# A change to a kernel

A Trainium2 kernel in raw Bass. Each change is traced through the code before it is run; then its result is given, and at the end why.

## The inputs

From the reference program:

~~~python
D_MODEL = 1024
BATCH = 1
SEQ = 1024
DEPTH = 1
CHUNK = 64
HEAD_DIM = 64
HEAD_UNIT = D_MODEL // (4 * HEAD_DIM)
SB_HEADS = HEAD_UNIT
DIFF_HEADS = HEAD_UNIT
CA_HEADS = HEAD_UNIT
SB_WIDTH = SB_HEADS * HEAD_DIM
DIFF_WIDTH = DIFF_HEADS * 2 * HEAD_DIM
CA_WIDTH = CA_HEADS * HEAD_DIM
MIX_WIDTH = SB_WIDTH + DIFF_WIDTH + CA_WIDTH
QKV_WIDTH = 3 * MIX_WIDTH
Q_BLOCK = 128
CA_LEFT_CHUNKS = 8
CA_BAND = (CA_LEFT_CHUNKS + 1) * CHUNK
CA_REL_CLIP = 128
T5_BUCKETS = 32
T5_MAX_DIST = 256
N_GROUPS = 4
EXPERTS_PER_GROUP = 8
N_EXPERTS = N_GROUPS * EXPERTS_PER_GROUP
TOP_K_INNER = 2
D_EXPERT = 512
MOE_BLOCK = 128
EPS = 1e-6
kernel_name = "hybrid_sb_diff_chunk_hmoe"
_drawn_inputs = setup_inputs
def setup_inputs(seed: int = 0) -> dict:
    key = jax.random.key(seed)
    ks = jax.random.split(key, 20)
    f32 = jnp.float32
    def nrm(k, shape, scale):
        return jax.random.normal(k, shape, f32) * scale
    return {
        'x': nrm(ks[0], (BATCH, SEQ, D_MODEL), 1.0),
        't5_bias': nrm(ks[1], (T5_BUCKETS, DIFF_HEADS), 0.1),
        'attn_norm': 1.0 + nrm(ks[2], (DEPTH, D_MODEL), 0.02),
        'w_in': nrm(ks[3], (DEPTH, D_MODEL, QKV_WIDTH), D_MODEL ** -0.5),
        'diff_qk_norm': 1.0 + nrm(ks[4], (DEPTH, 2, HEAD_DIM), 0.02),
        'diff_lambda': nrm(ks[5], (DEPTH, 4, HEAD_DIM), 0.1),
        'diff_subln': 1.0 + nrm(ks[6], (DEPTH, 2 * HEAD_DIM), 0.02),
        'ca_qk_norm': 1.0 + nrm(ks[7], (DEPTH, 2, HEAD_DIM), 0.02),
        'ca_rel_bias': nrm(ks[8], (DEPTH, 2 * CA_REL_CLIP + 1, CA_HEADS), 0.1),
        'w_out': nrm(ks[9], (DEPTH, MIX_WIDTH, D_MODEL), MIX_WIDTH ** -0.5),
        'ffn_norm': 1.0 + nrm(ks[10], (DEPTH, D_MODEL), 0.02),
        'router_group_w': nrm(ks[11], (DEPTH, D_MODEL, N_GROUPS), D_MODEL ** -0.5),
        'router_group_b': nrm(ks[12], (DEPTH, N_GROUPS), 0.01),
        'router_expert_w': nrm(ks[13], (DEPTH, D_MODEL, N_EXPERTS), D_MODEL ** -0.5),
        'router_expert_b': nrm(ks[14], (DEPTH, N_EXPERTS), 0.01),
        'expert_w_gate': nrm(ks[15], (DEPTH, N_EXPERTS, D_MODEL, D_EXPERT), D_MODEL ** -0.5),
        'expert_w_up': nrm(ks[16], (DEPTH, N_EXPERTS, D_MODEL, D_EXPERT), D_MODEL ** -0.5),
        'expert_w_down': nrm(ks[17], (DEPTH, N_EXPERTS, D_EXPERT, D_MODEL), D_EXPERT ** -0.5),
    }
def setup_inputs(seed=0):
    import zlib
    import numpy as np
    out = dict(_drawn_inputs(seed))
    spreads = {}
    factors = {'ca_qk_norm': 8.0,
     'ca_rel_bias': 20.58,
     'router_group_b': 12.213,
     'router_expert_b': 15.423,
     'diff_subln': 3.133,
     'ffn_norm': 3.533}
    for name, (base, spread) in spreads.items():
        noise = np.random.default_rng([zlib.crc32(name.encode()), seed]).standard_normal(out[name].shape)
        drawn = base * np.exp(spread * noise) if base else spread * noise
        out[name] = __import__('jax').numpy.asarray(drawn.astype(out[name].dtype))
    for name, factor in factors.items():
        out[name] = (out[name] * factor).astype(out[name].dtype)
    return out
~~~

## The kernel

This version passes the check below. Parts that the changes do not touch are left out, as marked.

~~~python
import math
from contextlib import ExitStack
import numpy as np
import concourse.bass as bass
from concourse import mybir
ALU = mybir.AluOpType
ACT = mybir.ActivationFunctionType
AX = mybir.AxisListType
F32 = mybir.dt.float32
BF16 = mybir.dt.bfloat16
I32 = mybir.dt.int32
U32 = mybir.dt.uint32
P = 128
BANK = 512
EPS = 1e-6
# ... lines 16 to 24 left out
def t5_runs(lo, hi):
    half = T5_BUCKETS // 2
    exact = half // 2
    runs = []
    for rel in range(lo, hi):
# ... lines 30 to 32 left out
        else:
            b = exact + int(np.float32(np.log(np.float32(n / exact))) / np.float32(math.log(T5_MAX_DIST / exact))
                            * np.float32(half - exact))
            b = min(b, half - 1)
        b += half if rel > 0 else 0
# ... lines 38 to 42 left out
def hybrid_block(nc, x, t5_bias, attn_norm, w_in, diff_qk_norm, diff_lambda, diff_subln, ca_qk_norm,
                 ca_rel_bias, w_out, ffn_norm, group_w, group_b, expert_w, expert_b, w_gate, w_up, w_down, out):
    _, S, D = x.shape
    QKV = w_in.shape[2]
    NE, _, DE = w_gate.shape[1:]
    NG = group_w.shape[2]
    EG = NE // NG
    T = S // P
    KD = D // P
    KE = DE // P
    CH = QKV // BANK
    NR = NG + NE
    NB = NE + TOP * S // P
    SBW = D // 4
# ... lines 57 to 68 left out
    f_rows = nc.dram_tensor("f_rows", [S, D], F32).ap()
    y_rows = nc.dram_tensor("y_rows", [TOP * S, D], F32).ap()
    with ExitStack() as ctx:
# ... lines 72 to 75 left out
        arena = sb("arena", [P, 49152])
# ... lines 77 to 87 left out
        x_all = part(16384, T, D)
        aT = part(24576, KD, S)
        merged = part(24576, T, D)
        w_in_ring = part(32768, 2, KD, BANK)
        a_buf = part(40960, 2, D)
        norm_junk = part(43008, D)
# ... lines 94 to 101 left out
        pt_sb = part(38912, 2, BANK)
        work = part(40960, 6, S)
        squares = part(47104, 2, T, P)
        w_out_sb = part(0, KD, D)
        h2 = part(32768, T, D)
        m_stage = part(22528, 2, D)
        mT = part(40960, 2, KD, P)
        f_buf = part(43008, 2, D)
        fT = part(45056, KD, P)
        out_junk = part(46080, D)
        gu_ring = part(0, 2, KD, 2 * DE)
        gu_first = part(8192, KD, 2 * DE)
        dn_ring = part(2 * KD * 2 * DE, 3, KE, D)
        xg = part(40960, D)
# ... lines 116 to 119 left out
        y_sb = part(44544, D)
# ... lines 121 to 128 left out
        logits = part(47616, T, NR)
        y_tiles = part(0, T, TOP, D)
        ident = sb("ident", [P, P])
        attn_gain = sb("attn_gain", [P, D])
# ... lines 133 to 138 left out
        mhalf = sb("mhalf", [P, 2 * T * 2])
        ss = sb("ss", [P, T])
        ms = sb("ms", [P, T])
        rstd = sb("rstd", [P, T])
# ... lines 143 to 154 left out
        w_r = sb("w_r", [P, KD, NR])
        b_r = sb("b_r", [P, NR])
# ... lines 157 to 199 left out
        psum = ctx.enter_context(nc.psum_tensor("psum", [P, 8, BANK], F32))
# ... lines 201 to 218 left out
        def attention_sems(kind):
            names = ["squared", "qk_ms_ready", "qk_rstd_ready", "staged", "q_tp", "k_tp", "qT_ready",
# ... lines 221 to 233 left out
        SBS, DFS, CAS = attention_sems("sb"), attention_sems("df"), attention_sems("ca")
        s_wout = sem("s_wout"); s_x_again = sem("s_x_again")
        c_stage = sem("c_stage"); c_tp = sem("c_tp"); c_mT_act = sem("c_mT_act"); c_mT_dve = sem("c_mT_dve")
        c_acc = sem("c_acc"); c_h2 = sem("c_h2"); c_sq = sem("c_sq"); c_ms = sem("c_ms"); c_rstd = sem("c_rstd")
        c_f = sem("c_f"); c_fsaved = sem("c_fsaved"); c_ftp = sem("c_ftp")
        c_fT_act = sem("c_fT_act"); c_fT_dve = sem("c_fT_dve"); c_lg = sem("c_lg"); c_logits = sem("c_logits")
# ... lines 240 to 250 left out
        class Plan:
            def __init__(self, kind, s, q, k, v, o, pairs):
                self.kind, self.s, self.q, self.k, self.v, self.o, self.pairs = kind, s, q, k, v, o, pairs
# ... lines 254 to 268 left out
        CA = Plan("ca", CAS, CA_Q, CA_K, CA_V, CA_O, CA_PAIRS)
        def cols(first, p, width=P, step=P):
            return bass.ds(p * step + first, width)
        def wait_alone(eng, semaphore, value):
            eng.wait_ge(semaphore, value)
            eng.sem_inc(s_waits_met, 1)
# ... lines 275 to 281 left out
        def _(sp):
            for i in range(4):
                sp.dma_start(x_all[:, i, :], x_rows[i * P:(i + 1) * P, :]).then_inc(s_x[i], 16)
            sp.dma_start(attn_gain[:, :], attn_norm.to_broadcast([P, D])).then_inc(s_gain, 16)
# ... lines 286 to 289 left out
            for j in range(2):
                sp.dma_start(w_in_ring[:, j, :, :], w_in_tiles[:, :, j * BANK:(j + 1) * BANK]).then_inc(w_landed[j], 16)
            with sp.Fori(1, CH // 2) as i:
                for j in range(2):
                    sp.wait_ge(acc_ready, i * 2 * T + (j - 1) * T)
                    sp.dma_start(w_in_ring[:, j, :, :], w_in_tiles[:, :, bass.ds(i * 2 * BANK + j * BANK, BANK)]) \
                        .then_inc(w_landed[j], 16)
            def bias_loads(a, line, width, tiles):
                with sp.Fori(0, a.pairs) as p:
                    sp.wait_ge(a.s["z_read"], p * a.units + 2)
                    for m in range(tiles):
                        src = bass.AP(line.tensor, (p * tiles + m) * line.shape[1], [[1, P], [1, width]])
                        sp.dma_start(bias_tiles[:, m, 0:width], src).then_inc(a.s["bias_landed"], 16)
            sp.wait_ge(n_a, T)
            sp.dma_start(attn_gain[:, :], ffn_norm.to_broadcast([P, D])).then_inc(s_gain, 16)
            sp.wait_ge(s_lines_out, 32)
            sp.wait_ge(acc_act, 2 + CH * T // 2)
            sp.wait_ge(acc_dve, 2 + CH * T // 2)
            bias_loads(DF, t5_line, S, 1)
            sp.wait_ge(DFS["merged_ready"], DF_PAIRS * DF.results)
            bias_loads(CA, ca_line, CA_W, 2)
            sp.wait_ge(CAS["o_read"], 2 + CA.pairs * CA.results)
            sp.wait_ge(CAS["staged"], 2 * (CA.pairs + 1))
            sp.dma_start(w_out_sb, w_out[0].rearrange("(k p) n -> p k n", p=P)).then_inc(s_wout, 16)
            for j in range(2):
                half = T // 2 * P
                sp.dma_start(h2[:, j * (T // 2):(j + 1) * (T // 2), :],
                             x_rows[j * half:(j + 1) * half, :].rearrange("(t p) d -> p t d", p=P)).then_inc(s_x_again, 16)
            sp.dma_start(gu_first[:, :, 0:DE], w_gate[0, 0].rearrange("(k p) n -> p k n", p=P)).then_inc(gate_landed, 16)
# ... lines 319 to 325 stand in the diff
                slot = (b + 1) % 2
                sp.wait_ge(xg_landed, b * 16 + 16)
                wait_alone(sp, u_ready, b)
                sp.wait_ge(gate_landed, b * 16)
                sp.dma_start(gu_ring[:, slot, :, 0:DE], w_gate[0, e, :, :].rearrange("(k p) n -> p k n", p=P)) \
                    .then_inc(gate_landed, 16)
                sp.wait_ge(up_landed, b * 16)
                sp.dma_start(gu_ring[:, slot, :, DE:2 * DE], w_up[0, e, :, :].rearrange("(k p) n -> p k n", p=P)) \
                    .then_inc(up_landed, 16)
                sp.wait_ge(y_ready, b * 2)
                sp.wait_ge(down_landed, b * 16)
                sp.dma_start(dn_ring[:, b % 3, :, :], w_down[0, e, :, :].rearrange("(k p) n -> p k n", p=P)) \
                    .then_inc(down_landed, 16)
            sp.wait_ge(y_stored, last_b * 16 + 16)
            sp.wait_ge(y_ready, last_b * 2 + 6)
            y_t = y_rows.rearrange("(t c p) d -> p t c d", p=P, c=TOP)
            for i in range(4):
                sp.dma_start(y_tiles[:, i, :, :], y_t[:, i, :, :]).then_inc(s_y[i], 16)
            for i in range(4):
                sp.wait_ge(s_y[i], 48)
                sp.dma_start(y_tiles[:, 4 + i, :, :], y_t[:, 4 + i, :, :]).then_inc(s_y[i], 16)
            out_t = out[0].rearrange("(t p) d -> t p d", p=P)
            for t in range(T):
                sp.wait_ge(f_out, t + 1)
                sp.dma_start(out_t[t], h2[:, t, :]).then_inc(out_stored, 16)
            sp.wait_ge(out_stored, 16 * T)
        @block.tensor
        def _(pe):
# ... lines 354 to 359 stand in the diff
            def transpose_tile(src, first_bank):
                for k in range(KD):
                    last = pe.transpose(psum[:, first_bank + k // 4, (k % 4) * P:(k % 4 + 1) * P],
                                        src[:, k * P:(k + 1) * P], ident[:, :])
                return last
            with pe.Fori(0, T // 2) as i:
                for j in range(2):
                    pe.wait_ge(n_a, i * 2 + (j + 1))
                    pe.wait_ge(n_aT_act, i * 2 + (j + 1))
                    pe.wait_ge(n_aT_dve, i * 2 + (j + 1))
                    transpose_tile(a_buf[:, j, :], 2 * j).then_inc(n_tp, 1)
            with pe.Fori(0, CH // 2) as i:
                for j in range(2):
                    pe.wait_ge(w_landed[j], i * 16 + 16)
                    for t in range(T):
                        pe.wait_ge(n_aT_act, 2 + t + 1)
# ... lines 376 to 381 left out
            def transpose_qk(a, p):
                pe.wait_ge(a.s["staged"], p * 2 + 2)
# ... lines 384 to 391 left out
            def logits_of(a, p, u):
# ... lines 393 to 396 left out
                for c in range(0, n * P, BANK):
                    w = min(BANK, n * P - c)
                    last = pe.matmul(psum[:, 2 * m + c // BANK, 0:w], qT[rows, t * P:(t + 1) * P],
# ... lines 400 to 426 left out
            with pe.Fori(0, SB.pairs) as p:
# ... lines 428 to 434 left out
            pe.wait_ge(SBS["o_read"], 2 + SB.pairs * SB.results)
            with pe.Fori(0, DF.pairs) as p:
# ... lines 437 to 442 left out
                        logits_of(DF, p, 2 * s + 1)
                    if s >= 2:
                        result_of(DF, p, s - 2)
            pe.wait_ge(DFS["merged_ready"], DF.pairs * DF.results)
            with pe.Fori(0, CA.pairs) as p:
                transpose_qk(CA, p)
                for s in range(CA.units + 2):
                    if s >= 2:
                        transpose_weights(CA, p, s - 2, work[:, (s - 2) % 4, :])
                    if s < CA.units:
                        logits_of(CA, p, s)
                    if s >= 2:
                        result_of(CA, p, s - 2)
            pe.wait_ge(CAS["o_read"], 2 + CA.pairs * CA.results)
            def merged_tile(i, j):
# ... lines 458 to 477 stand in the diff
                for k in range(KD):
# ... lines 479 to 490 stand in the diff
            for t in range(T - 1):
                later = T - 1 - t
                rhs = bass.AP(hot_sum[:, t, :].tensor, t * NE, [[T * NE, P], [0, later], [1, NE]])
                pe.matmul(ranks[:, t + 1:T, :], ones_b[:, :], rhs, start=(t == 0), stop=False, skip_group_check=True)
            pe.matmul(ranks, tri[:, :], hot_sum[:, :, :], start=False, stop=True, skip_group_check=True)
            for t in range(T):
                last = pe.matmul(psum[:, 1, 0:NE], ones_b[:, :], hot_sum[:, t, :], start=(t == 0), stop=(t == T - 1))
            last.then_inc(r_counted, 1)
            pe.wait_ge(r_vals, 1)
            n = 0
            for t in range(T):
                for c in range(TOP):
                    last = pe.matmul(psum[:, 2, 0:3 * NB], pos_hot[:, c, t, :],
                                     blk_vals[:, c, t, :, :].rearrange("p a b -> p (a b)"),
                                     start=(n == 0), stop=(n == TOP * T - 1))
# ... lines 506 to 528 left out
            def down(b, slot):
# ... lines 530 to 533 left out
                for n in range(2):
                    for k in range(KE):
                        last = pe.matmul(psum[:, 2 + n, :], hT[:, k, :], dn_ring[:, slot, k, n * BANK:(n + 1) * BANK],
# ... lines 537 to 543 left out
            with pe.Fori(1, last_b + 1) as b:
# ... lines 545 to 551 left out
        def _(act):
            act.sem_inc(n_aT_act, 2)
            act.sem_inc(n_sq, 1)
            act.sem_inc(c_sq, 1)
            act.sem_inc(acc_act, 2)
            for a in (SB, DF, CA):
                act.sem_inc(a.s["pt_sb0"], 1)
            act.sem_inc(SBS["o_read"], 2)
            act.sem_inc(c_mT_act, 1)
            act.sem_inc(y_act, 1)
# ... lines 562 to 568 left out
            for half in range(2):
                for n, gain in enumerate((diff_qk_norm, ca_qk_norm)):
                    act.dma_start(qk_gain[HEAD * half:HEAD * (half + 1), 2 * n:2 * n + 2],
# ... lines 572 to 574 left out
            act.dma_start(w_r[:, :, NG:NR], expert_w[0].rearrange("(k p) n -> p k n", p=P)).then_inc(s_const, 16)
            act.dma_start(b_r[:, 0:NG], group_b.to_broadcast([P, NG])).then_inc(s_const, 16)
            act.dma_start(b_r[:, NG:NR], expert_b.to_broadcast([P, NE])).then_inc(s_const, 16)
            def copy_half(dst, src, done):
                act.copy(dst, src).then_inc(done, 1)
            with act.Fori(0, T // 4) as i:
                for j in range(4):
                    act.wait_ge(s_x[j], i * 16 + 16)
                    act.wait_ge(n_sq, i * 4 + (j + 1))
                    act.activation(norm_junk, x_all[:, bass.ds(i * 4 + j, 1), :].rearrange("p a b -> p (a b)"), ACT.Square,
                                   accum_out=ss[:, bass.ds(i * 4 + j, 1)]).then_inc(n_sq, 1)
            with act.Fori(0, T // 2) as i:
                for j in range(2):
                    act.wait_ge(n_tp, i * 2 + (j + 1))
                    act.copy(aT[:, 0:4, bass.ds(i * 2 * P + j * P, P)],
# ... lines 590 to 595 left out
            with act.Fori(0, CH) as i:
                for t in range(0, T, 2):
                    act.wait_ge(acc_ready, i * T + (t + 1))
                    act.copy(proj[:, t, bass.ds(i * BANK, BANK)], psum[:, 4 + t % 4, :]).then_inc(acc_act, 1)
            def copy_kT(a, p, gain):
                act.wait_ge(a.s["k_tp"], p + 1)
                for c in range(2):
                    act.activation(kT[:, c * BANK:(c + 1) * BANK], psum[:, 2 + c, :], ACT.Copy, scale=gain) \
                        .then_inc(a.s["kT_ready"], 1)
            def copy_pt0(a, p, r):
# ... lines 606 to 608 left out
                act.copy(pt_sb[:, 0, 0:w], psum[:, 4, 0:w]).then_inc(a.s["pt_sb0"], 1)
            def squares_of(a, p):
                for n, first in enumerate((a.q, a.k)):
                    act.wait_ge(a.s["qk_ms_ready"], p * 2 + 1)
                    act.activation(squares[:, n, :, :], proj[:, :, cols(first, p)], ACT.Square) \
                        .then_inc(a.s["squared"], 1)
            def exp_rows(a, p, u, slot, stat, m):
# ... lines 616 to 618 left out
                act.activation(work[:, slot, 0:w], work[:, slot, 0:w], ACT.Exp, bias=low[:, stat, m:m + 1], scale=-1.0,
                               accum_out=total[:, stat, m:m + 1]).then_inc(a.s["summed" if a.kind == "df" else "p_ready"], 1)
# ... lines 621 to 634 left out
            def sb_merge(p, r):
                act.wait_ge(SBS["o_ready"], p * SB.results + (r + 1))
                act.copy(merged[:, r // 2, cols(SB_O + HEAD * (r % 2), p, HEAD)], psum[:, 6 + r % 2, 0:HEAD]) \
# ... lines 638 to 640 left out
            with act.Fori(0, SB.pairs) as p:
# ... lines 642 to 651 left out
            act.wait_ge(SBS["o_read"], 2 + SB.pairs * SB.results)
            act.preload_act_table_set("exp_and_others")
            squares_of(DF, 0)
            with act.Fori(0, DF.pairs) as p:
# ... lines 656 to 658 left out
                        copy_pt0(DF, p, s - 2)
                    if s < T:
                        for m in range(2):
                            exp_rows(DF, p, 2 * s + m, 2 * (s % 3) + m, s % 4, m)
                    if s == 2:
                        squares_of(DF, p + 1)
            act.wait_ge(DFS["merged_ready"], DF.pairs * DF.results)
            squares_of(CA, 0)
            with act.Fori(0, CA.pairs) as p:
                copy_kT(CA, p, qk_gain[:, 3:4])
                for s in range(CA.units + 2):
                    if s >= 2:
                        copy_pt0(CA, p, s - 2)
                    if s < CA.units:
                        exp_rows(CA, p, s, s % 4, s % 4, 0)
# ... lines 674 to 692 stand in the diff
            act.activation(e_sec[:, :], e_gap[:, :], ACT.Exp).then_inc(r_esec, 1)
            def copy_xT(b):
                act.wait_ge(x_tp, b + 1)
                act.copy(xT[:, 0:4, :], psum[:, 4, :].rearrange("p (a b) -> p a b", a=4)).then_inc(xT_act, 1)
            def silu_of(b):
                act.wait_ge(g_ready, b + 1)
                act.activation(silu, psum[:, 0, :], ACT.Silu).then_inc(silu_ready, 1)
            def copy_hT(b):
                act.wait_ge(h_tp, b + 1)
                act.copy(hT, psum[:, 6, :].rearrange("p (a b) -> p a b", a=KE)).then_inc(hT_ready, 1)
            def copy_y(b, first=False):
                act.wait_ge(y_ready, b * 2 + 5)
                if not first:
                    act.wait_ge(y_stored, b * 16)
                act.copy(y_sb[:, 0:BANK], psum[:, 2, :]).then_inc(y_act, 1)
# ... lines 708 to 718 left out
            with act.Fori(1, last_b) as b:
# ... lines 720 to 723 left out
        def _(dve):
            dve.sem_inc(n_aT_dve, 2)
            dve.sem_inc(acc_dve, 2)
            for a in (SB, DF, CA):
                dve.sem_inc(a.s["pt_sb1"], 1)
                dve.sem_inc(a.s["z_read"], 2)
            for a in (DF, CA):
                dve.sem_inc(a.s["o_read"], 2)
                dve.sem_inc(a.s["qk_ms_ready"], 2)
            dve.sem_inc(c_mT_dve, 1)
            dve.sem_inc(c_h2, 2)
            dve.sem_inc(c_logits, 1)
            dve.sem_inc(y_dve, 1)
            dve.memset(ones[:, :], 1.0)
            dve.memset(mhalf[:, :], -0.5).then_inc(s_dve_const, 1)
            dve.wait_ge(s_gain, 16)
            for t in range(T):
                dve.wait_ge(n_sq, t + 2)
                dve.tensor_scalar(ms[:, t:t + 1], ss[:, t:t + 1], 1.0 / D, EPS, ALU.mult, ALU.add).then_inc(n_ms, 1)
# ... lines 743 to 745 left out
                dve.scalar_tensor_tensor(a_buf[:, t % 2, :], x_all[:, t, :], rstd[:, t:t + 1], attn_gain[:, :],
                                         ALU.mult, ALU.mult).then_inc(n_a, 1)
# ... lines 748 to 756 left out
            for n in range(2):
                if n:
                    dve.wait_ge(s_lam_sum, n)
                dve.tensor_tensor_reduce(out=lam_junk[:, :], in0=lam_in[:, 2 * n * HEAD:(2 * n + 1) * HEAD],
                                         in1=lam_in[:, (2 * n + 1) * HEAD:(2 * n + 2) * HEAD], scale=1.0, scalar=0.0,
                                         op0=ALU.mult, op1=ALU.add, accum_out=lam_sum[:, n:n + 1]).then_inc(s_lam_sum, 1)
# ... lines 763 to 766 left out
            for c in (0, 2):
                dve.tensor_scalar(qk_gain[:, c:c + 1], qk_gain[:, c:c + 1], SCALE, None, ALU.mult).then_inc(s_lam, 1)
            dve.tensor_scalar(subln[:, :], subln[:, :], 1.0 - LAM_INIT, None, ALU.mult).then_inc(s_lam, 1)
            with dve.Fori(0, CH) as i:
                for t in range(1, T, 2):
                    dve.wait_ge(acc_ready, i * T + (t + 1))
                    dve.tensor_copy(proj[:, t, bass.ds(i * BANK, BANK)], psum[:, 4 + t % 4, :]).then_inc(acc_dve, 1)
            dve.wait_ge(s_lam, 5)
            def copy_qT(a, p, gain):
                dve.wait_ge(a.s["q_tp"], p + 1)
                for c in range(2):
                    dve.tensor_scalar(qT[:, c * BANK:(c + 1) * BANK], psum[:, c, :], gain, None, ALU.mult) \
# ... lines 779 to 786 left out
            def mean_squares(a, p):
                dve.wait_ge(a.s["squared"], p * 2 + 2)
                dve.tensor_reduce(qk_ss[:, :, :].rearrange("p n g -> p (n g)"),
                                  squares.rearrange("p n t (h d) -> p (n t h) d", h=2), AX.X, ALU.add) \
                    .then_inc(a.s["qk_ms_ready"], 1)
                dve.wait_ge(a.s["qk_ms_ready"], p * 2 + 3)
                dve.tensor_scalar(qk_ms[:, :, :], qk_ss[:, :, :], 1.0 / HEAD, EPS, ALU.mult, ALU.add) \
                    .then_inc(a.s["qk_ms_ready"], 1)
            def biased(a, p, u, slot, stat, m, tile):
# ... lines 796 to 799 left out
                dve.tensor_tensor_reduce(out=work[:, slot, 0:w], in0=banks(2 * (u % 2), 2)[:, 0:w],
                                         in1=bias_tiles[:, tile, 0:w][:, ::-1], scale=-1.0, scalar=-LOWEST,
                                         op0=ALU.add, op1=ALU.min, accum_out=low[:, stat, m:m + 1]) \
# ... lines 803 to 810 left out
            def sb_softplus(p, u):
                w, buf = SB.keys(u // 2)[1] * P, u % 2
                dve.wait_ge(SBS["lp_ready"], p * SB.units + (u + 1))
                dve.scalar_tensor_tensor(work[:, 2 + buf, 0:w], banks(2 * buf, 2)[:, 0:w], 0.0, work[:, 2 + buf, 0:w],
                                         ALU.max, ALU.add).then_inc(SBS["sp_ready"], 1)
            def sb_exponent(p, u):
                w, buf = SB.keys(u // 2)[1] * P, u % 2
                dve.wait_ge(SBS["sp_masked"], p * SB.units + (u + 1))
                dve.tensor_tensor_scan(work[:, 4 + buf, 0:w][:, ::-1], ones[:, 0:1].to_broadcast([P, w]),
                                       work[:, 2 + buf, 0:w][:, ::-1], 0.0, ALU.mult, ALU.add).then_inc(SBS["scanned"], 1)
# ... lines 821 to 823 left out
            with dve.Fori(0, SB.pairs) as p:
# ... lines 825 to 832 left out
            def df_mix(p, t):
# ... lines 834 to 837 left out
                dve.tensor_scalar(mix[:, st:st + 1], inv[:, st, 1:2], total[:, st, 0:1], neg_lam[:, :], ALU.mult,
                                  ALU.mult).then_inc(DFS["inverse"], 1)
                w, buf = (t + 1) * P, 2 * (t % 3)
                dve.wait_ge(DFS["inverse"], p * 2 * T + (2 * t + 2))
                dve.scalar_tensor_tensor(work[:, buf, 0:w], work[:, buf + 1, 0:w], mix[:, st:st + 1], work[:, buf, 0:w],
                                         ALU.mult, ALU.add).then_inc(DFS["p_ready"], 1)
            def df_result(p, t):
                dve.wait_ge(DFS["o_ready"], p * T + (t + 1))
                dve.tensor_scalar(yd[:, t % 2, :], psum[:, 6 + t % 2, 0:P], inv[:, t % 4, 0:1], None, ALU.mult) \
                    .then_inc(DFS["o_read"], 1)
                dve.wait_ge(DFS["o_read"], p * T + (t + 3))
                dve.tensor_tensor_reduce(out=yd_junk[:, :], in0=yd[:, t % 2, :], in1=yd[:, t % 2, :], scale=1.0,
                                         scalar=0.0, op0=ALU.mult, op1=ALU.add,
                                         accum_out=yd_ss[:, t % 2:t % 2 + 1]).then_inc(DFS["yd_ss_ready"], 1)
                dve.wait_ge(DFS["yd_ss_ready"], p * T + (t + 1))
                dve.tensor_scalar(yd_ms[:, t % 2:t % 2 + 1], yd_ss[:, t % 2:t % 2 + 1], 1.0 / P, EPS, ALU.mult,
                                  ALU.add).then_inc(DFS["yd_ms_ready"], 1)
            def df_merge(p, t):
                dve.wait_ge(DFS["yd_rstd_ready"], p * T + (t + 1))
                dve.scalar_tensor_tensor(merged[:, t, cols(DF_O, p)], yd[:, t % 2, :], yd_rstd[:, t % 2:t % 2 + 1],
                                         subln[:, :], ALU.mult, ALU.mult).then_inc(DFS["merged_ready"], 1)
            dve.wait_ge(SBS["o_read"], 2 + SB.pairs * SB.results)
            mean_squares(DF, 0)
            with dve.Fori(0, DF.pairs) as p:
# ... lines 862 to 879 left out
            dve.wait_ge(DFS["merged_ready"], DF.pairs * DF.results)
            mean_squares(CA, 0)
            with dve.Fori(0, CA.pairs) as p:
                copy_qT(CA, p, qk_gain[:, 2:3])
                mask_bias(CA, p, 2)
                dve.wait_ge(CAS["bias_ready"], p + 1)
                for s in range(CA.units + 3):
# ... lines 887 to 891 left out
                    if 1 <= s <= CA.units:
                        dve.wait_ge(CAS["p_ready"], p * CA.units + s)
                        dve.reciprocal(inv[:, (s - 1) % 4, 0:1], total[:, (s - 1) % 4, 0:1]).then_inc(CAS["inverse"], 1)
                    if s == 5:
                        mean_squares(CA, p + 1)
                    if s >= 3:
                        r = s - 3
                        dve.wait_ge(CAS["o_ready"], p * CA.results + (r + 1))
                        dve.wait_ge(CAS["inverse"], p * CA.results + (r + 1))
                        dve.tensor_scalar(merged[:, r // 2, cols(CA_O + HEAD * (r % 2), p, HEAD)],
                                          psum[:, 6 + r % 2, 0:HEAD], inv[:, r % 4, 0:1], None, ALU.mult) \
                            .then_inc(CAS["o_read"], 1)
            def row(tensor, i, j):
                return tensor[:, bass.ds(i * 2 + j, 1), :].rearrange("p a b -> p (a b)")
            dve.wait_ge(CAS["o_read"], 2 + CA.pairs * CA.results)
# ... lines 907 to 933 stand in the diff
                    ins.then_inc(told, 1)
                    dve.wait_ge(told, 1)
                else:
                    steps[0] += 1
                    ins.then_inc(r_dve, 1)
                    dve.wait_ge(r_dve, steps[0])
            def over(ap, axis, n):
                dims = [list(d) for d in ap.ap]
                return bass.AP(ap.tensor, ap.offset, dims[:1 + axis] + [[0, n]] + dims[1 + axis:])
            dve.wait_ge(c_logits, T + 1)
            step(dve.memset(g8[:, :, :], LOWEST))
            step(dve.tensor_copy(g8[:, :, 0:NG], logits[:, :, 0:NG]))
            for t in range(T):
                last = dve.max(g_top[:, t, :], g8[:, t, :])
            step(last)
            for t in range(T):
                last = dve.max_index(g_idx[:, t, :], g_top[:, t, :], g8[:, t, :])
            step(last)
            step(dve.tensor_tensor(g_exp[:, :, :], logits[:, :, 0:NG], over(g_top[:, :, 0], 1, NG), ALU.subtract), r_gexp_in)
            step(dve.tensor_copy(g_sel[:, :], g_idx[:, :, 0]))
            step(dve.tensor_tensor(g_hot[:, :, :], over(iota_f[:, 0:NG], 0, T), over(g_sel[:, :], 1, NG), ALU.is_equal))
            step(dve.tensor_tensor(e_all[:, :, :, :], logits[:, :, NG:NR].rearrange("p t (g e) -> p t g e", g=NG),
                                   over(g_hot[:, :, :], 2, EG), ALU.mult))
            step(dve.tensor_reduce(e8[:, :, :], e_all[:, :, :, :].rearrange("p t g e -> p t e g"), AX.X, ALU.add))
# ... lines 958 to 965 left out
            step(dve.scalar_tensor_tensor(eid[:, :, :], over(g_sel[:, :], 1, TOP), float(EG), e_idf[:, :, :], ALU.mult,
                                          ALU.add))
# ... lines 968 to 970 left out
            step(dve.tensor_tensor(hot_sum[:, :, :], hot[:, 0, :, :], hot[:, 1, :, :], ALU.add), r_hot)
            dve.wait_ge(r_gexp, 1)
            step(dve.tensor_reduce(g_sum[:, :], g_exp[:, :, :], AX.X, ALU.add))
            step(dve.reciprocal(g_w[:, :], g_sum[:, :]))
            dve.wait_ge(r_esec, 1)
            step(dve.tensor_scalar(e_den[:, :], e_sec[:, :], 1.0, None, ALU.add))
            step(dve.reciprocal(e_inv[:, :], e_den[:, :]))
            step(dve.tensor_tensor(gates[:, :, 0], g_w[:, :], e_inv[:, :], ALU.mult))
            step(dve.tensor_tensor(gates[:, :, 1], gates[:, :, 0], e_sec[:, :], ALU.mult))
            dve.wait_ge(r_counted, 1)
            step(dve.tensor_scalar(cnt_i[:, :], psum[:, 1, 0:NE], float(P - 1), None, ALU.add))
            step(dve.tensor_scalar(cnt_i[:, :], cnt_i[:, :], 7, None, ALU.arith_shift_right))
            step(dve.tensor_scalar(nblk[:, :], cnt_i[:, :], 1.0, None, ALU.max))
            step(dve.tensor_tensor_scan(blk_end[:, :], ones[:, 0:1].to_broadcast([P, NE]), nblk[:, :], 0.0, ALU.mult,
                                        ALU.add))
            step(dve.tensor_tensor(blk_start[:, :], blk_end[:, :], nblk[:, :], ALU.subtract))
            ranks = psum[:, 0, 0:T * NE].rearrange("p (t e) -> p t e", t=T)
            for c in range(TOP):
                step(dve.tensor_tensor(picked[:, c, :, :], ranks, hot[:, c, :, :], ALU.mult))
            step(dve.tensor_reduce(rank[:, :, :], picked[:, :, :, :], AX.X, ALU.add))
            for c in range(TOP):
                step(dve.tensor_tensor(picked[:, c, :, :], over(blk_start[:, :], 0, T), hot[:, c, :, :], ALU.mult))
            step(dve.tensor_reduce(first_blk[:, :, :], picked[:, :, :, :], AX.X, ALU.add))
# ... lines 994 to 998 left out
            step(dve.tensor_tensor(blk[:, :, :], first_blk[:, :, :], hi_f[:, :, :], ALU.add))
            for c in range(TOP):
# ... lines 1001 to 1004 left out
                step(dve.tensor_scalar(blk_vals[:, c, :, 0, :], blk_hot[:, c, :, :], part_id[:, 0:1], None, ALU.mult))
                step(dve.tensor_tensor(blk_vals[:, c, :, 1, :], blk_hot[:, c, :, :], over(tile_id[:, :], 1, NB), ALU.mult))
                step(dve.tensor_scalar(blk_vals[:, c, :, 2, :], blk_hot[:, c, :, :], float(c), None, ALU.mult))
            step(dve.tensor_scalar(last_i[0:1, 0:1], blk_end[0:1, NE - 1:NE], 1.0, None, ALU.subtract), r_vals)
            step(dve.tensor_tensor(be_cmp[:, :, :], over(blk_end[0:1, :], 0, NB), over(iota_f[0:1, 0:NB], 1, NE), ALU.is_le))
            step(dve.tensor_reduce(be_f[:, :], be_cmp[:, :, :], AX.X, ALU.add))
# ... lines 1011 to 1013 left out
            step(dve.tensor_scalar(empty[:, :], told[:, 0, :], 0.0, 65536.0, ALU.is_equal, ALU.mult))
            step(dve.scalar_tensor_tensor(empty[:, :], told[:, 0, :], 1.0, empty[:, :], ALU.subtract, ALU.add))
            step(dve.scalar_tensor_tensor(row_f[:, 0, :], told[:, 1, :], float(P), empty[:, :], ALU.mult, ALU.add))
            step(dve.scalar_tensor_tensor(row_f[:, 1, :], told[:, 1, :], float(P), row_f[:, 0, :], ALU.mult, ALU.add))
            step(dve.scalar_tensor_tensor(row_f[:, 1, :], told[:, 2, :], float(P), row_f[:, 1, :], ALU.mult, ALU.add))
# ... lines 1019 to 1022 left out
            def hidden(b):
                dve.wait_ge(u_ready, b + 2)
                dve.wait_ge(silu_ready, b + 1)
                dve.tensor_tensor(hid, silu, psum[:, 1, :], ALU.mult).then_inc(h_ready, 1)
            def copy_y(b, first=False):
# ... lines 1028 to 1030 left out
                dve.tensor_copy(y_sb[:, BANK:2 * BANK], psum[:, 3, :]).then_inc(y_dve, 1)
# ... lines 1032 to 1041 left out
            with dve.Fori(1, last_b) as b:
                block_of(b)
            copy_y(last_b)
            for t in range(T):
                dve.wait_ge(s_y[t % 4], 16 * (t // 4 + 3))
                dve.scalar_tensor_tensor(h2[:, t, :], y_tiles[:, t, 0, :], gates[:, t, 0:1], h2[:, t, :], ALU.mult,
                                         ALU.add).then_inc(f_part, 1)
                dve.wait_ge(f_part, t + 1)
                dve.scalar_tensor_tensor(h2[:, t, :], y_tiles[:, t, 1, :], gates[:, t, 1:2], h2[:, t, :], ALU.mult,
                                         ALU.add).then_inc(f_out, 1)
        @block.gpsimd
        def _(pool):
            pool.sem_inc(c_fsaved, 32)
# ... lines 1055 to 1059 left out
            for t in range(T):
                pool.wait_ge(n_ms, t + 1)
                pool.tensor_tensor(rstd[:, t:t + 1], ms[:, t:t + 1], mhalf[:, 0:1], ALU.pow).then_inc(n_rstd, 1)
# ... lines 1063 to 1066 left out
            for lo, hi, bucket in t5_runs(-(S - 1), P):
                run = t5_sb[:, P - hi:P - lo]
                last = pool.tensor_scalar(run, run, lines_in[:, bucket:bucket + 1], None, ALU.add)
            last.then_inc(s_lines, 1)
            near = P + CLIP
            pool.tensor_scalar(ca_sb[:, near:CA_LINE], ca_sb[:, near:CA_LINE], lines_in[:, T5_BUCKETS:T5_BUCKETS + 1],
                               None, ALU.add)
# ... lines 1074 to 1082 left out
            def stage_plain(a, p):
                for first, stage in ((a.q, q_stage), (a.k, k_stage)):
                    pool.tensor_copy(stage, proj[:, :, cols(first, p)]).then_inc(a.s["staged"], 1)
            def root_mean_squares(a, p):
                pool.wait_ge(a.s["qk_ms_ready"], p * 2 + 4)
                pool.tensor_tensor(qk_rstd[:, :, :], qk_ms[:, :, :], mhalf[:, :].rearrange("p (a b) -> p a b", a=2),
                                   ALU.pow).then_inc(a.s["qk_rstd_ready"], 1)
            def stage_normed(a, p, part_no):
# ... lines 1091 to 1095 left out
                last = pool.tensor_tensor(stage[:, :, h * HEAD:(h + 1) * HEAD], proj[:, :, cols(first + h * HEAD, p, HEAD)],
                                          bass.AP(r.tensor, r.offset, [*[list(d) for d in r.ap], [0, HEAD]]), ALU.mult)
                if h == 1:
                    last.then_inc(a.s["staged"], 1)
# ... lines 1100 to 1107 left out
            with pool.Fori(0, SB.pairs) as p:
# ... lines 1109 to 1116 left out
            pool.wait_ge(SBS["o_read"], 2 + SB.pairs * SB.results)
# ... lines 1118 to 1120 left out
            with pool.Fori(0, DF.pairs) as p:
                for s in range(T + 4):
                    if 3 <= s < T + 3:
                        t = s - 3
                        pool.wait_ge(DFS["yd_ms_ready"], p * T + (t + 1))
                        pool.tensor_tensor(yd_rstd[:, t % 2:t % 2 + 1], yd_ms[:, t % 2:t % 2 + 1], mhalf[:, 0:1],
                                           ALU.pow).then_inc(DFS["yd_rstd_ready"], 1)
                    if s == 3:
                        pool.wait_ge(DFS["k_tp"], p + 1)
                        root_mean_squares(DF, p + 1)
                    if 4 <= s < 8:
                        stage_normed(DF, p + 1, s - 4)
            pool.wait_ge(DFS["merged_ready"], DF.pairs * DF.results)
            root_mean_squares(CA, 0)
            for n in range(4):
                stage_normed(CA, 0, n)
            with pool.Fori(0, CA.pairs) as p:
                pool.wait_ge(CAS["k_tp"], p + 1)
                root_mean_squares(CA, p + 1)
# ... lines 1140 to 1153 stand in the diff
            pool.wait_ge(xg_zero, 1)
            pool.wait_ge(c_fsaved, 16 * T + 32)
            def gather(b):
                pool.tensor_copy(tok_col[:, :], row_i[:, 0, bass.ds(b, 1)]).then_inc(tok_ready, 1)
                wait_alone(pool, tok_ready, b + 1)
                pool.indirect_dma_start(out=xg, out_offset=None, in_=f_rows,
                                        in_offset=bass.IndirectOffsetOnAxis(ap=tok_col[:, 0:1], axis=0),
                                        bounds_check=S - 1, oob_is_err=False).then_inc(xg_landed, 16)
            def scatter(b):
                pool.wait_ge(y_act, b + 2)
                pool.wait_ge(y_dve, b + 2)
                pool.tensor_copy(row_col[:, :], row_i[:, 1, bass.ds(b, 1)]).then_inc(row_ready, 1)
                wait_alone(pool, row_ready, b + 1)
                pool.indirect_dma_start(out=y_rows, out_offset=bass.IndirectOffsetOnAxis(ap=row_col[:, 0:1], axis=0),
                                        in_=y_sb, in_offset=None, bounds_check=TOP * S - 1,
# ... lines 1169 to 1173 left out
            with pool.Fori(1, last_b + 1) as b:
# ... lines 1175 to 1200 left out
~~~

## The check

Each version is built for the chip and then run in the instruction-level simulator with its race detector on. The run must end, and the outputs must be finite and agree with the reference within bounds. A version can fail by a data race, a semaphore race, a deadlock, NaN or inf, wrong values, a read of memory that it has not written, or a refusal by the build. The simulator fills memory that was never written with NaN and refuses most reads of bytes that still belong to an earlier tile.

## Change 1, to the kernel above

~~~diff
--- before.py
+++ after.py
@@ -319,7 +319,7 @@
             sp.dma_start(gu_first[:, :, DE:2 * DE], w_up[0, 0].rearrange("(k p) n -> p k n", p=P)).then_inc(up_landed, 16)
             sp.dma_start(dn_ring[:, 0, :, :], w_down[0, 0].rearrange("(k p) n -> p k n", p=P)).then_inc(down_landed, 16)
             sp.wait_ge(r_idx, 1)
-            sp.wait_ge(c_acc, 2 * T)
+            sp.wait_ge(c_acc, 4 + 2 * T)
             last_b = sp.value_load(last_i[0:1, 0:1], min_val=NE - 1, max_val=NB - 2)
             with sp.Fori(1, last_b + 1) as b:
                 e = sp.value_load(be_i[0:1, bass.ds(b, 1)], min_val=0, max_val=NE - 1)
@@ -354,6 +354,7 @@
             for a in (SB, DF, CA):
                 for g in range(2):
                     pe.sem_inc(a.s[f"pt{g}"], a.group_no(g, 0)[1])
+            pe.sem_inc(c_acc, 4)
             pe.sem_inc(u_ready, 1)
             pe.sem_inc(y_ready, 4)
             pe.wait_ge(s_ident, 2)
@@ -458,20 +459,20 @@
                 pe.wait_ge(c_stage, i * 2 + (j + 1))
                 pe.wait_ge(c_mT_act, i * 2 + (j + 1))
                 pe.wait_ge(c_mT_dve, i * 2 + (j + 1))
-                transpose_tile(m_stage[:, j, :], 0).then_inc(c_tp, 1)
+                transpose_tile(m_stage[:, j % 2, :], 0).then_inc(c_tp, 1)
             def out_tile(i, j):
                 pe.wait_ge(c_mT_act, i * 2 + (j + 2))
                 pe.wait_ge(c_mT_dve, i * 2 + (j + 2))
                 for n in range(2):
                     pe.wait_ge(c_h2, i * 4 + (2 * j + n + 1))
                     for k in range(KD):
-                        last = pe.matmul(psum[:, 2 + n, :], mT[:, j, k, :], w_out_sb[:, k, n * BANK:(n + 1) * BANK],
+                        last = pe.matmul(psum[:, 2 + n, :], mT[:, j % 2, k, :], w_out_sb[:, k, n * BANK:(n + 1) * BANK],
                                          start=(k == 0), stop=(k == KD - 1))
                     last.then_inc(c_acc, 1)
             def f_tile(i, j):
                 pe.wait_ge(c_f, i * 2 + (j + 1))
                 pe.wait_ge(c_logits, i * 2 + (j + 1))
-                transpose_tile(f_buf[:, j, :], 4).then_inc(c_ftp, 1)
+                transpose_tile(f_buf[:, j % 2, :], 4).then_inc(c_ftp, 1)
             def router_tile(i, j):
                 pe.wait_ge(c_fT_act, i * 2 + (j + 1))
                 pe.wait_ge(c_fT_dve, i * 2 + (j + 1))
@@ -479,12 +480,19 @@
                     last = pe.matmul(psum[:, 6, 0:NR], fT[:, k, :], w_r[:, k, :], start=(k == 0), stop=(k == KD - 1))
                 last.then_inc(c_lg, 1)
             pe.wait_ge(s_wout, 16)
-            with pe.Fori(0, T // 2) as i:
-                for j in range(2):
-                    merged_tile(i, j)
+            merged_tile(0, 0)
+            merged_tile(0, 1)
+            out_tile(0, 0)
+            with pe.Fori(0, T // 2 - 1) as i:
+                for j in (1, 2):
+                    merged_tile(i, j + 1)
                     out_tile(i, j)
-                    f_tile(i, j)
-                    router_tile(i, j)
+                    f_tile(i, j - 1)
+                    router_tile(i, j - 1)
+            out_tile(T // 2 - 1, 1)
+            for j in range(2):
+                f_tile(T // 2 - 1, j)
+                router_tile(T // 2 - 1, j)
             pe.wait_ge(r_hot, 1)
             pe.wait_ge(s_pool_const, 1)
             ranks = psum[:, 0, 0:T * NE].rearrange("p (t e) -> p t e", t=T)
@@ -674,19 +682,36 @@
                     if s == 4:
                         squares_of(CA, p + 1)
             act.wait_ge(CAS["o_read"], 2 + CA.pairs * CA.results)
-            with act.Fori(0, T // 2) as i:
-                for j in range(2):
-                    act.wait_ge(c_tp, i * 2 + (j + 1))
-                    act.copy(mT[:, j, 0:4, :], psum[:, 0, :].rearrange("p (a b) -> p a b", a=4)).then_inc(c_mT_act, 1)
-                    act.wait_ge(c_h2, i * 4 + (2 * j + 4))
-                    act.wait_ge(c_sq, i * 2 + (j + 1))
-                    act.activation(out_junk, h2[:, bass.ds(i * 2 + j, 1), :].rearrange("p a b -> p (a b)"), ACT.Square,
-                                   accum_out=ss[:, bass.ds(i * 2 + j, 1)]).then_inc(c_sq, 1)
-                    act.wait_ge(c_f, i * 2 + (j + 1))
-                    act.wait_ge(c_fsaved, i * 32 + 16 * (j + 2))
-                    act.dma_start(f_rows[bass.ds(i * 2 * P + j * P, P), :], f_buf[:, j, :]).then_inc(c_fsaved, 16)
-                    act.wait_ge(c_ftp, i * 2 + (j + 1))
-                    act.copy(fT[:, 0:4, :], psum[:, 4, :].rearrange("p (a b) -> p a b", a=4)).then_inc(c_fT_act, 1)
+            def copy_mT(i, j):
+                act.wait_ge(c_tp, i * 2 + (j + 1))
+                act.wait_ge(c_acc, i * 4 + 2 * j)
+                act.copy(mT[:, j % 2, 0:4, :], psum[:, 0, :].rearrange("p (a b) -> p a b", a=4)).then_inc(c_mT_act, 1)
+            def square_sum(i, j):
+                act.wait_ge(c_h2, i * 4 + (2 * j + 4))
+                act.wait_ge(c_sq, i * 2 + (j + 1))
+                act.activation(out_junk, h2[:, bass.ds(i * 2 + j, 1), :].rearrange("p a b -> p (a b)"), ACT.Square,
+                               accum_out=ss[:, bass.ds(i * 2 + j, 1)]).then_inc(c_sq, 1)
+            def store_f(i, j):
+                act.wait_ge(c_f, i * 2 + (j + 1))
+                act.wait_ge(c_fsaved, i * 32 + 16 * (j + 2))
+                act.dma_start(f_rows[bass.ds(i * 2 * P + j * P, P), :], f_buf[:, j % 2, :]).then_inc(c_fsaved, 16)
+            def copy_fT(i, j):
+                act.wait_ge(c_ftp, i * 2 + (j + 1))
+                act.copy(fT[:, 0:4, :], psum[:, 4, :].rearrange("p (a b) -> p a b", a=4)).then_inc(c_fT_act, 1)
+            copy_mT(0, 0)
+            copy_mT(0, 1)
+            square_sum(0, 0)
+            store_f(0, 0)
+            with act.Fori(0, T // 2 - 1) as i:
+                for j in (1, 2):
+                    copy_mT(i, j + 1)
+                    square_sum(i, j)
+                    copy_fT(i, j - 1)
+                    store_f(i, j)
+            square_sum(T // 2 - 1, 1)
+            copy_fT(T // 2 - 1, 0)
+            store_f(T // 2 - 1, 1)
+            copy_fT(T // 2 - 1, 1)
             act.wait_ge(r_gexp_in, 1)
             act.activation(g_exp[:, :, :], g_exp[:, :, :], ACT.Exp).then_inc(r_gexp, 1)
             act.wait_ge(r_esec_in, 1)
@@ -907,27 +932,47 @@
             dve.wait_ge(s_pool_const, 1)
             dve.wait_ge(s_gain, 32)
             dve.wait_ge(s_x_again, 32)
-            with dve.Fori(0, T // 2) as i:
-                for j in range(2):
-                    dve.wait_ge(c_tp, i * 2 + (j + 1))
-                    dve.tensor_copy(mT[:, j, 4:8, :], psum[:, 1, :].rearrange("p (a b) -> p a b", a=4)) \
-                        .then_inc(c_mT_dve, 1)
-                    for n in range(2):
-                        half = h2[:, bass.ds(i * 2 + j, 1), n * BANK:(n + 1) * BANK].rearrange("p a b -> p (a b)")
-                        dve.wait_ge(c_acc, i * 4 + (2 * j + n + 1))
-                        dve.tensor_tensor(half, psum[:, 2 + n, :], half, ALU.add).then_inc(c_h2, 1)
-                    dve.wait_ge(c_sq, i * 2 + (j + 2))
-                    dve.tensor_scalar(ms[:, bass.ds(i * 2 + j, 1)], ss[:, bass.ds(i * 2 + j, 1)], 1.0 / D, EPS, ALU.mult,
-                                      ALU.add).then_inc(c_ms, 1)
-                    dve.wait_ge(c_rstd, i * 2 + (j + 1))
-                    dve.wait_ge(c_fsaved, i * 32 + 16 * (j + 1))
-                    dve.scalar_tensor_tensor(f_buf[:, j, :], row(h2, i, j), rstd[:, bass.ds(i * 2 + j, 1)],
-                                             attn_gain[:, :], ALU.mult, ALU.mult).then_inc(c_f, 1)
-                    dve.wait_ge(c_ftp, i * 2 + (j + 1))
-                    dve.tensor_copy(fT[:, 4:8, :], psum[:, 5, :].rearrange("p (a b) -> p a b", a=4)) \
-                        .then_inc(c_fT_dve, 1)
-                    dve.wait_ge(c_lg, i * 2 + (j + 1))
-                    dve.tensor_tensor(row(logits, i, j), psum[:, 6, 0:NR], b_r[:, :], ALU.add).then_inc(c_logits, 1)
+            def copy_mT(i, j):
+                dve.wait_ge(c_tp, i * 2 + (j + 1))
+                dve.wait_ge(c_acc, i * 4 + 2 * j)
+                dve.tensor_copy(mT[:, j % 2, 4:8, :], psum[:, 1, :].rearrange("p (a b) -> p a b", a=4)) \
+                    .then_inc(c_mT_dve, 1)
+            def residual(i, j):
+                for n in range(2):
+                    half = h2[:, bass.ds(i * 2 + j, 1), n * BANK:(n + 1) * BANK].rearrange("p a b -> p (a b)")
+                    dve.wait_ge(c_acc, i * 4 + (2 * j + n + 5))
+                    dve.tensor_tensor(half, psum[:, 2 + n, :], half, ALU.add).then_inc(c_h2, 1)
+            def copy_fT(i, j):
+                dve.wait_ge(c_ftp, i * 2 + (j + 1))
+                dve.tensor_copy(fT[:, 4:8, :], psum[:, 5, :].rearrange("p (a b) -> p a b", a=4)).then_inc(c_fT_dve, 1)
+            def second_norm(i, j):
+                dve.wait_ge(c_sq, i * 2 + (j + 2))
+                dve.tensor_scalar(ms[:, bass.ds(i * 2 + j, 1)], ss[:, bass.ds(i * 2 + j, 1)], 1.0 / D, EPS, ALU.mult,
+                                  ALU.add).then_inc(c_ms, 1)
+                dve.wait_ge(c_rstd, i * 2 + (j + 1))
+                dve.wait_ge(c_fsaved, i * 32 + 16 * (j + 1))
+                dve.scalar_tensor_tensor(f_buf[:, j % 2, :], row(h2, i, j), rstd[:, bass.ds(i * 2 + j, 1)],
+                                         attn_gain[:, :], ALU.mult, ALU.mult).then_inc(c_f, 1)
+            def router_logits(i, j):
+                dve.wait_ge(c_lg, i * 2 + (j + 1))
+                dve.tensor_tensor(row(logits, i, j), psum[:, 6, 0:NR], b_r[:, :], ALU.add).then_inc(c_logits, 1)
+            copy_mT(0, 0)
+            copy_mT(0, 1)
+            residual(0, 0)
+            second_norm(0, 0)
+            with dve.Fori(0, T // 2 - 1) as i:
+                for j in (1, 2):
+                    copy_mT(i, j + 1)
+                    residual(i, j)
+                    copy_fT(i, j - 1)
+                    second_norm(i, j)
+                    router_logits(i, j - 1)
+            residual(T // 2 - 1, 1)
+            copy_fT(T // 2 - 1, 0)
+            second_norm(T // 2 - 1, 1)
+            router_logits(T // 2 - 1, 0)
+            copy_fT(T // 2 - 1, 1)
+            router_logits(T // 2 - 1, 1)
             steps = [0]
             def step(ins, told=None):
                 if told is not None:
@@ -1140,14 +1185,22 @@
                 for n in range(4):
                     stage_normed(CA, p + 1, n)
             pool.wait_ge(CAS["o_read"], 2 + CA.pairs * CA.results)
-            with pool.Fori(0, T // 2) as i:
+            def stage_merged(i, j):
+                pool.wait_ge(c_tp, i * 2 + (j - 1))
+                pool.tensor_copy(m_stage[:, j % 2, :], merged[:, bass.ds(i * 2 + j, 1), :].rearrange("p a b -> p (a b)")) \
+                    .then_inc(c_stage, 1)
+            def inverse_root(i, j):
+                pool.wait_ge(c_ms, i * 2 + (j + 1))
+                pool.tensor_tensor(rstd[:, bass.ds(i * 2 + j, 1)], ms[:, bass.ds(i * 2 + j, 1)], mhalf[:, 0:1],
+                                   ALU.pow).then_inc(c_rstd, 1)
+            for j in range(2):
+                pool.tensor_copy(m_stage[:, j, :], merged[:, j, :]).then_inc(c_stage, 1)
+            with pool.Fori(0, T // 2 - 1) as i:
                 for j in range(2):
-                    pool.wait_ge(c_mT_act, i * 2 + (j + 1))
-                    pool.tensor_copy(m_stage[:, j, :], merged[:, bass.ds(i * 2 + j, 1), :].rearrange("p a b -> p (a b)")) \
-                        .then_inc(c_stage, 1)
-                    pool.wait_ge(c_ms, i * 2 + (j + 1))
-                    pool.tensor_tensor(rstd[:, bass.ds(i * 2 + j, 1)], ms[:, bass.ds(i * 2 + j, 1)], mhalf[:, 0:1],
-                                       ALU.pow).then_inc(c_rstd, 1)
+                    stage_merged(i, j + 2)
+                    inverse_root(i, j)
+            for j in range(2):
+                inverse_root(T // 2 - 1, j)
             pool.wait_ge(c_h2, 2 * T + 2)
             pool.memset(xg, 0.0).then_inc(xg_zero, 1)
             pool.wait_ge(r_table, 1)
~~~

### Trace

1. Hunks in order.
- SP: the wait on `c_acc` becomes `4 + 2 * T`.
- PE setup: adds `pe.sem_inc(c_acc, 4)`.
- PE tile functions: `m_stage`, `mT` and `f_buf` are indexed with `j % 2`.
- PE loop: skewed into a prologue, 3 trips over j in (1, 2), and an epilogue. Banks 0-1 (mT transposes), 2-3 (out), 4-5 (f transposes) and 6 (router) are kept.
- ACT: split into `copy_mT`, `square_sum`, `store_f` and `copy_fT`, with a new `c_acc` wait in `copy_mT`.
- DVE: the same skew. `residual` now waits at `+5`.
- Pool: `m_stage` tiles 0 and 1 are staged with no wait, later ones wait on `c_tp`. `inverse_root` is split off.

2. Coverage, with T = 8 and t = 2i + j. The trips i = 0..2 with j = 1, 2 give t = 1..6.
- PE: M0 M1 O0, then M(t+1) O(t) F(t-1) R(t-1), then O7 F6 R6 F7 R7. Each of M, O, F and R covers 0..7 once.
- ACT: cM0 cM1 sq0 st0, then cM(t+1) sq(t) cF(t-1) st(t), then sq7 cF6 st7 cF7. Complete.
- DVE: cM0 cM1 res0 norm0, then cM(t+1) res(t) cF(t-1) norm(t) log(t-1), then res7 cF6 norm7 log6 cF7 log7. Complete.
- Pool: stage 0, 1, then stage(t+2), inv(t) for t = 0..5, then inv6 inv7. Complete.
- The largest dynamic index is `i * 2 + j` = 4 + 3 = 7, inside T. Only PE increments `c_acc` in the printed lines.

3. `c_acc` offsets. After O(k) the value is 4 + 2(k+1). `residual` waits for 2t + n + 5, which is increment n+1 of O(t): t = 0 gives 5 and 6, t = 7 gives 19 and 20. SP's 20 means O7 finished, as the later overwrite of `w_out_sb` by `gu_ring` slot 0 needs.

4. Does `act.wait_ge(c_acc, i * 4 + 2 * j)` protect `mT`? Tile t waits for 2t, while O(t-2) ends at 2t + 2. For t = 2 the wait is 4, met by the initial increment alone, yet slot 0 is read by O0, which ends at 6. The wait is one tile too weak, so it does not close the question.

5. What else orders `mT[:, t % 2]` writes after O(t-2)?
- On DVE, cM(t) comes after res(t-2), which waited for both `c_acc` increments of O(t-2): for t = 2, res0 waits for 5 and 6 before cM2.
- On ACT, cM(t) comes after sq(t-2), whose `c_h2 >= 2(t-2) + 4` is met only after both halves of res(t-2), and those waited on O(t-2).
- For t = 7, ACT's sq5 and DVE's res5 come before cM7.
- `c_tp >= t + 1` also comes from M(t), queued behind O(t-2). The Trainium skill's TensorE page states that matmuls complete in program order.
The overwrite is therefore ordered explicitly on both engines, and the weak wait is redundant.

6. `m_stage` reuse. Staging t waits for `c_tp >= t - 1`, so M(0..t-2) are finished, and M(t-2) was the reader of slot t % 2. For t = 2 the wait is 1, for t = 7 it is 6. `c_tp` starts from zero, since `copy_mT` for tile 0 waits for 1. M(t) waits for `c_stage >= t + 1`.

7. Early staging of tile 1. `m_stage` spans elements 22528-24576 of `arena`. `proj`'s placement is left out. ACT and Pool are its printed CA readers. ACT's last squares are waited on through `squared` by `mean_squares`, before later `o_read` increments. Pool's own last staging is earlier on Pool, and Pool waits for the full CA `o_read`, so the contents of `merged` are ready too. The stage tensors' addresses are left out, but tile 0 and tile 1 share one producer gate.

8. PSUM.
- Banks 0-1: M(t) waits for `c_mT_act` and `c_mT_dve` at t + 1. With 1 initially, copy t-1 is finished. M1 waits for 2, after both tile-0 copies.
- Banks 2-3: O(t), half n, waits for `c_h2 >= 2t + n + 1` with 2 initially. For t = 1, n = 0 the value 3 is res0's first half.
- Banks 4-5: F(t) follows R(t-1), which waited for both copies cF(t-1).
- Bank 6: F(t) needs `c_logits >= t + 1`, so with 1 initially log(t-1) has read the bank before R(t).
No TensorE write meets another engine in a bank, the collision the Trainium skill's PSUM page warns of.

9. `fT` reuse. cF(t) waits for F(t), and F(t) waited for log(t-1), which waited for R(t-1). R(t-1) has finished reading, on both ACT's half and DVE's half.

10. `f_buf` reuse. norm(t) waits for `c_fsaved >= 16(t + 1)`. With 32 initially, t = 2 needs 48, so store 0 has landed. Has PE also read the slot? norm(t) follows DVE's cF(t-1), which waits for `c_ftp >= t`, so F(t-2) has finished. norm7 follows cF6. st(t) waits for 32 + 16t, so one store at a time feeds `c_fsaved`. `c_f >= t + 1` precedes each store.

11. Statistics. sq(t) waits for `c_h2 >= 2t + 4`, both halves of tile t. norm(t) waits for `c_sq >= t + 2`, one initial plus t + 1. This also orders DVE's own write of `h2` before its read. inv(t) waits for `c_ms`, and norm waits for `c_rstd >= t + 1`. `out_junk` is reused only after `c_sq >= t + 1`.

12. Can the skew deadlock? Middle trip t = 3.
- M4 needs stage4, done by Pool before inv2 with `c_tp >= 3` (M2 finished), and cM3 from trip 2.
- O3 needs cM3 and res2, both earlier.
- ACT and DVE run cM4 after M4. DVE's res3 needs O3, ACT's sq3 needs res3.
- F2 needs norm2 and log1, both in DVE's trip 2. norm2 needs inv2, behind stage4 only.
- cF2 needs F2, which sits behind O3, as res3 does. norm3 needs sq3, issued on ACT before cF2, and inv3 behind stage5, which needs M3.
- R2 needs both cF2, log2 needs R2, and st3 needs norm3.
Could F2 wait on DVE's later log2? It needs `c_logits >= 3`, which log1 supplies. Every wait points backwards.

13. Ends. The first trip needs only norm0 for F0, with `c_logits` 1 initially. In the tail O7 needs cM7 and res6, F6 needs norm6 and log5, R6 needs cF6, and F7 needs norm7 and `c_logits >= 8` = log6. log6 waits for R6, which precedes F7 on PE. All drain.

14. Later users. The memset of `xg` (40960-41984, `mT` slot 0) waits for `c_h2 >= 18`, so O7 and hence O6 have finished. `dn_ring` slot 1 (20480-24576) over `m_stage` waits for `c_acc` 20, after every transpose. Gathers wait for `16 * T + 32`, so all stores have landed. The operands keep their engines and memories, and Pool never touches PSUM.

15. Weighing. The one inaccurate line is the `c_acc` wait in `copy_mT`, one tile too low. The riskiest access, overwriting `mT` slot t % 2, is closed by DVE's `dve.wait_ge(c_acc, i * 4 + (2 * j + n + 5))` in the earlier residual and by ACT's `act.wait_ge(c_h2, i * 4 + (2 * j + 4))`. No race, cycle or wrong count was found, so the forecast is a pass, with what remains in the omitted addresses.

Verdict before the run: it passes the check (chance of passing: 92 in 100).

### Result

The version failed with a data race.

~~~text
RaceCondition: Single-core race (core 0)
WRITE(arena) without proper synchronization with prior op READ(arena) which is Pool instruction #193, but this WRITE is only synchronized with Pool instructions through #192.
Prior Instruction I-5212 :  PL TensorTensor out=[dt.float32@arena_set+32768:[[49152, 128], [128, 8], [1, 64]]] in=[dt.float32@arena_set:R[Pool_tmp_5219][[49152, 128], [3072, 8], [1, 64]], dt.float32@qk_rstd_set:[[32, 128], [2, 8], [0, 64]]] op=AluOpType.mult 
Current Instruction I-5246 :  PL TensorCopy out=[dt.float32@arena_set+23552:[[49152, 128], [1, 1024]]] in=[dt.float32@arena_set+25600:[[49152, 128], [1, 1024]]]  update:S[c_stage]++1
~~~

## Why change 1 failed

Another version passed the same check. Against the failing version:

~~~diff
--- before.py
+++ after.py
@@ -684,7 +684,7 @@
             act.wait_ge(CAS["o_read"], 2 + CA.pairs * CA.results)
             def copy_mT(i, j):
                 act.wait_ge(c_tp, i * 2 + (j + 1))
-                act.wait_ge(c_acc, i * 4 + 2 * j)
+                act.wait_ge(c_acc, i * 4 + (2 * j + 2))
                 act.copy(mT[:, j % 2, 0:4, :], psum[:, 0, :].rearrange("p (a b) -> p a b", a=4)).then_inc(c_mT_act, 1)
             def square_sum(i, j):
                 act.wait_ge(c_h2, i * 4 + (2 * j + 4))
@@ -934,7 +934,7 @@
             dve.wait_ge(s_x_again, 32)
             def copy_mT(i, j):
                 dve.wait_ge(c_tp, i * 2 + (j + 1))
-                dve.wait_ge(c_acc, i * 4 + 2 * j)
+                dve.wait_ge(c_acc, i * 4 + (2 * j + 2))
                 dve.tensor_copy(mT[:, j % 2, 4:8, :], psum[:, 1, :].rearrange("p (a b) -> p a b", a=4)) \
                     .then_inc(c_mT_dve, 1)
             def residual(i, j):
@@ -1193,6 +1193,7 @@
                 pool.wait_ge(c_ms, i * 2 + (j + 1))
                 pool.tensor_tensor(rstd[:, bass.ds(i * 2 + j, 1)], ms[:, bass.ds(i * 2 + j, 1)], mhalf[:, 0:1],
                                    ALU.pow).then_inc(c_rstd, 1)
+            pool.wait_ge(CAS["staged"], 2 * (CA.pairs + 1))
             for j in range(2):
                 pool.tensor_copy(m_stage[:, j, :], merged[:, j, :]).then_inc(c_stage, 1)
             with pool.Fori(0, T // 2 - 1) as i:
~~~

The message names the pair: Pool read I-5212, a CA `stage_normed` multiply reading eight rows of stride 3072 in `arena`, and Pool write I-5246, the `m_stage` copy at 23552 = 22528 + 1024, slot 1. Eight rows of 3072 are 24576 elements, so slot 1 is columns 2048 to 3071 of row 7 if `proj` starts at 0.

The last CA trip still runs `stage_normed(CA, p + 1, n)` for a pair that nobody consumes, so the preceding `o_read` wait does not imply that this staging ended. The checker's rule, from the message, is that program order on Pool is no synchronization: the write was ordered only through #192, the read is #193.

Before the change, tile 1 waited for `c_mT_act` at 2 and followed a `c_ms` wait at 1. Both go back to the tile-0 copy's `c_stage` increment, issued on Pool after the staging. The new prologue dropped both.

The repair's `pool.wait_ge(CAS["staged"], 2 * (CA.pairs + 1))` waits for every staging round, the last included. That truly orders the pair.

On a chip (not run) only the checker likely objects: both operands start at partition 0, so each Q7 core reads and writes its own 16 partitions, and the Trainium skill's GPSIMD page has a core start the next instruction only after finishing its share.

The trace in hindsight. Step 7 went wrong. It reached the right pair and closed it with "Pool's own last staging is earlier on Pool, and Pool waits for the full CA `o_read`". The first half treats issue order as synchronization; the second assumes that `o_read` covers the extra staging.

Two printed places argue against that. SP waits for the CA `o_read` and then separately for `sp.wait_ge(CAS["staged"], 2 * (CA.pairs + 1))`, which is needed only because the last staging has no consumer. The diff also deletes `pool.wait_ge(c_mT_act, i * 2 + (j + 1))` and moves the first `inverse_root` behind the tile-1 copy, which took away the round trip that had ordered slot 1.

The overlap could be inferred: `proj` needs 8 × 3072 = 24576 elements, and `aT` begins at 24576 with `w_in_ring` above it, which leaves 0 to 24576. Step 15 then repeated "No race". Step 6 checked only reuse of `m_stage` between tiles, not the older data beneath it.

To carry over. When a prologue hoists a write out of a loop, list the waits it loses and check the region's earlier readers on the same engine, especially a prefetch for a trip that never comes; this checker wants a wait or an explicit drain there even on one Pool queue.
